# A change to a kernel

A Trainium2 kernel in Tile for eight cores. Each change is traced through the code before it is run; then its result is given, and at the end why.

## The inputs

From the reference program:

~~~python
D_MODEL = 2048
BATCH = 1
SEQ = 512
DEPTH = 1
CONV_WIDTH = D_MODEL // 2
CONV_KERNEL = 31
ATTN_WIDTH = D_MODEL - CONV_WIDTH
N_HEADS = 16
HEAD_DIM = ATTN_WIDTH // N_HEADS
MIX_WIDTH = CONV_WIDTH + ATTN_WIDTH
DILATED_PATTERNS = ((128, 1), (512, 4), (2048, 16))
SPLITS = (CONV_WIDTH, CONV_WIDTH, CONV_WIDTH, ATTN_WIDTH, ATTN_WIDTH, ATTN_WIDTH, ATTN_WIDTH)
IN_WIDTH = sum(SPLITS)
SPLIT_POINTS = tuple(int(i) for i in np.cumsum(SPLITS)[:-1])
RMS_EPS = 1e-6
LN_EPS = 1e-5
MASK_VALUE = -1e30
kernel_name = "hybrid_conformer_conv_dilated_attn"
_drawn_inputs = setup_float32
def setup_float32(seed: int = 0) -> dict:
    key = jax.random.key(0)
    ks = jax.random.split(key, 13)
    f32 = jnp.float32
    nrm = lambda k, shape, scale: jax.random.normal(k, shape, f32) * scale
    return {
        "x": nrm(ks[0], (BATCH, SEQ, D_MODEL), 1.0),
        "norm_g": 1.0 + nrm(ks[1], (DEPTH, D_MODEL), 0.02),
        "w_in": nrm(ks[2], (DEPTH, D_MODEL, IN_WIDTH), D_MODEL ** -0.5),
        "conv_w": nrm(ks[3], (DEPTH, CONV_KERNEL, CONV_WIDTH), CONV_KERNEL ** -0.5),
        "conv_b": nrm(ks[4], (DEPTH, CONV_WIDTH), 0.01),
        "conv_norm_g": 1.0 + nrm(ks[5], (DEPTH, CONV_WIDTH), 0.02),
        "conv_norm_b": nrm(ks[6], (DEPTH, CONV_WIDTH), 0.01),
        "conv_pw_w": nrm(ks[7], (DEPTH, CONV_WIDTH, CONV_WIDTH), CONV_WIDTH ** -0.5),
        "conv_pw_b": nrm(ks[8], (DEPTH, CONV_WIDTH), 0.01),
        "q_norm_g": 1.0 + nrm(ks[9], (DEPTH, HEAD_DIM), 0.02),
        "k_norm_g": 1.0 + nrm(ks[10], (DEPTH, HEAD_DIM), 0.02),
        "w_out": nrm(ks[11], (DEPTH, MIX_WIDTH, D_MODEL), MIX_WIDTH ** -0.5),
    }
def setup_float32(seed=0):
    import zlib
    import numpy as np
    out = dict(_drawn_inputs(seed))
    spreads = {}
    factors = {'norm_g': 6.809,
     'conv_b': 36.335,
     'conv_norm_g': 33.959,
     'conv_norm_b': 64.0,
     'conv_pw_b': 52.396,
     'q_norm_g': 8.0,
     'k_norm_g': 8.0}
    for name, (base, spread) in spreads.items():
        noise = np.random.default_rng([zlib.crc32(name.encode()), seed]).standard_normal(out[name].shape)
        drawn = base * np.exp(spread * noise) if base else spread * noise
        out[name] = jnp.asarray(drawn.astype(out[name].dtype))
    for name, factor in factors.items():
        out[name] = (out[name] * factor).astype(out[name].dtype)
    return out
def setup_inputs():
    return {k: jnp.asarray(v).astype(jnp.bfloat16) for k, v in setup_float32(0).items()}
~~~

## The kernel

This version passes the check below.

~~~python
import ml_dtypes
import numpy as np
from concourse import mybir
import concourse.bass as bass
from concourse.kernels.custom_comms.operand import get_peer_info
from concourse.libnrt import PhysicalAddress, logical_to_physical_core_id
BF = mybir.dt.bfloat16
F32 = mybir.dt.float32
ACT = mybir.ActivationFunctionType
ALU = mybir.AluOpType
GROUPS = [list(range(8))]
ORDER = (
    "val1:P: glu1:P: zv:D: bg10:P: zg:D: tg:A: bg11:P: up:D: ag10:P: us32:D: us12:A: us21:D: us23:D: us01:A: us13:D: "
    "ag11:P: us30:D: us33:D: us20:A: us31:D: us00:D: us02:A: us10:D: q00:P:4 q03:P: us03:D: us22:D: us11:D: zsb:D: "
    "conv:P:5 zsa:D: ttb:A: tta:A: sga:D: q01:P: cv:D: bc_sga:P: q02:P: sgb:D: bc_c:P: q20:P:6 q23:P: sq0:A: red0:D: "
    "q21:P: m20:D: rp0:P: mu:P:7 q22:P: dd:D: q30:P:0 q33:P: zk0:D: dsq:A: zn0:D: sq2:A: T0:P:1 var:P:2 qkT0:A: "
    "q10:P:3 q13:P: ve:D: red2:D: lr:P: m22:D: q11:P: rp2:P: lrb:D: lrp:P:5 S0:P:74 q12:P: l1:D: q31:P: mx00:D: "
    "sq1:A: l2:P: mx01:D: zk2:A: q32:P: red1:D: ex00:A: v00:P:1 m21:D: zn2:D: ex01:A: v01:P: rp1:P: rl00:D: sq3:A: "
    "dl00:D: rl01:D: T2:P:2 dl01:D: P00:P:5 vt0:A: v10:P:7 red3:D: zk1:A: l3:D: P01:P:4 v20:P:6 qkT2:A: m23:D: "
    "zn1:D: tl:A: v21:P: pt00:A: T1:P:1 pt01:A: v11:P: un:D: qkT1:A: O0:P:2 S1:P:35 vt1:D: S2:P:41 yb0:D: pw0:P:7 "
    "mx11:D: bc_yb0:P: rp3:P: mx20:D: ex11:A: pw1:P: mx21:D: ex20:A: pw2:P:2 rl11:D: mx10:D: pw3:P: ex21:A: y10:D: "
    "v30:P:5 ya0:D: ex10:A: y11:D: bc_ya0:P: v31:P: ya1:D: pob0:P:4 zn3:D: vt3:A: bc_ya1:P: zk3:D: dl11:D: rl20:D: "
    "rl10:D: T3:P:1 dl10:D: P11:P:3 dl20:D: qkT3:A: P10:P:7 rl21:D: P20:P:2 dl21:D: pt11:A: S3:P:50 pt10:A: "
    "poa00:P:4 pt20:A: mx31:D: poa30:P:1 mx30:D: ex31:A: P21:P:3 O1:P:7 poa01:P:4 ex30:A: rl31:D: poa11:P:2 dl31:D: "
    "fin0:D: pt21:A: P31:P:0 yb1:D: bc_o0:P: rl30:D: poa10:P:2 bc_yb1:P: dl30:D: pt31:A: vt2:D: P30:P:5 O2:P:4 "
    "pt30:A: poa20:P:3 yb2:D: bc_yb2:P: O3:P:7 pob1:P:2 yb3:D: bc_yb3:P: poa21:P:3 fin1:D: pob2:P:3 bc_o1:P: "
    "poa31:P:1 fin2:D: pob3:P:1 bc_o2:P: fin3:D: bc_o3:P:"
).split()
def input_shard_spec():
    all8 = ("core_a", "core_b", "hbm")
    return {
        "x": (None, None, all8),
        "norm_g": (None, all8),
        "conv_w": (None, None, all8),
        "conv_b": (None, all8),
        "w_out": (None, None, all8),
    }
def _mask_table():
    i = np.arange(128)[:, None]
    xx = np.arange(512)[None, :]
    d = i + 384 - xx
    c = ((d >= 0) & (d <= 128)).astype(np.float64)
    c += (d >= 0) & (d % 4 == 0)
    c += (d >= 0) & (d % 16 == 0)
    return np.where(c > 0, -np.log(np.maximum(c, 1.0)), 1e30).astype(np.float32)
def kernel(tc, ins, outs):
    nc = tc.nc
    x = ins["x"][0]
    w_in = ins["w_in"][0].rearrange("(r k p) (s c) -> p k r s c", k=2, p=128, s=7)
    out = outs[0][0]
    mask_d = nc.inline_tensor(_mask_table(), name="mask_tab")
    with tc.sbuf_pool(name="sb", bufs=1) as sb, tc.psum_pool(name="ps", bufs=1) as ps:
        def T(shape, dt, name):
            return sb.tile(shape, dt, name=name)
        def PK(shape, name, bank):
            return ps.tile(shape, F32, name=name, tag=f"k{bank}")
        def after(inst, dep):
            tc.add_manual_dep(inst.ins, dep.ins.name,
                              mybir.DependencyInfo(mybir.DependencyClass.Sync, mybir.DependencyReason.DATA))
            return inst
        h_all = [[T([128, 8, 256], BF, f"h_all{kt}{th}") for th in range(2)] for kt in range(2)]
        ss_all = T([128, 8, 4], F32, "ss_all")
        c_all = T([128, 8, 64], BF, "c_all")
        sga_all = T([128, 8, 64], BF, "sga_all")
        yb_all = [T([128, 8, 128], BF, f"yb_all{b}") for b in range(4)]
        ya_all = [T([128, 4, 8, 64], BF, f"ya_all{i}") for i in range(2)]
        o_all = [h_all[0][0], h_all[0][1], h_all[1][0], h_all[1][1]]
        shared = [t[:] for t in (*h_all[0], *h_all[1], ss_all, c_all, sga_all, *yb_all, *ya_all)]
        x_t = T([128, 4, 256], BF, "x_t")
        ident = T([128, 128], BF, "ident")
        identf_t = T([128, 160], F32, "identf_t")
        stage_g = T([2, 128], BF, "stage_g")
        stage_c = T([32, 128], BF, "stage_c")
        stage = T([32, 128], BF, "stage")
        g2 = T([128, 2, 64], BF, "g2")
        w_val, w_glu, w_bg, w_ag = (T([128, 2, 8, 128], BF, f"w_{n}") for n in ("val", "glu", "bg", "ag"))
        w_qkv = T([128, 2, 8, 384], BF, "w_qkv")
        w_pw = T([128, 8, 1024], BF, "w_pw")
        w_o = T([128, 16, 256], BF, "w_o")
        mask = T([128, 512], F32, "mask")
        warm = T([128, 512], BF, "warm")
        nc.vector.memset(ident[:], 0.0)
        nc.vector.memset(warm[:], 0.0)
        neghalf = T([128, 8], F32, "neghalf")
        nc.vector.memset(neghalf[:], -0.5)
        with tc.collective(replica_groups=GROUPS, shared_outs=shared, sems=20) as cc, tc.manual_schedule():
            sem_i = [0]
            done, done_o = cc.sems[18:20]
            bc_inc = nc.gpsimd.remote_dma_broadcast_local_sem_inc
            held = []
            def bcast(dst, src, **kw):
                s = cc.sems[sem_i[0]]
                sem_i[0] += 1
                inc = cc.remote_dma_broadcast_einops(dst, src, remote_sem=s, local_sem=done, **kw)
                if held:
                    cc.wait_inc(done, bc_inc, acquire_for_writing=[held.pop()])
                held.append(src)
                cc.wait_inc(s, inc, acquire=[dst])
            pid = nc.sync.partition_id()
            for hf in range(2):
                nc.scalar.dma_start(out=x_t[:, 2 * hf:2 * hf + 2, :],
                                    in_=x[hf * 256:(hf + 1) * 256, :].rearrange("(t p) c -> p t c", p=128))
            nc.scalar.dma_start(out=stage_g[:], in_=ins["norm_g"][0].rearrange("(r c) -> r c", c=128))
            nc.gpsimd.affine_select(out=ident[:], in_=ident[:], compare_op=ALU.not_equal, fill=1.0, base=0,
                                    pattern=[[-1, 128]], channel_multiplier=1)
            act_first = T([128, 8], F32, "act_first")
            nc.scalar.activation(act_first[:], neghalf[:], ACT.Tanh)
            nc.vector.memset(stage_c[:], 0.0)
            onesk = T([128, 128], BF, "onesk")
            nc.vector.memset(onesk[:], 1.0 / 1024.0)
            up = T([128, 546], BF, "up")
            nc.vector.memset(up[:, 0:32], 0.0)
            nc.vector.memset(up[:, 544:546], 0.0)
            def load_w(dst, s, kt, dep=None, r0=0, r1=8):
                i = nc.sync.dma_start(out=dst, in_=w_in[:, kt, r0:r1, s, bass.ds(pid * 128, 128)])
                if dep is not None:
                    after(i, dep)
                return i
            load_w(w_val[:, 0], 0, 0)
            load_w(w_glu[:, 0, 0:4], 1, 0, None, 0, 4)
            identf = identf_t[:, 0:128]
            rep32 = identf_t[:, 128:160]
            nc.vector.tensor_copy(identf, ident[:])
            nc.vector.tensor_reduce(rep32, ident[:].rearrange("p (s m) -> p m s", s=4), mybir.AxisListType.X, ALU.add)
            def warmup(n):
                wp = PK([128, 512], "wp", 0)
                for i in range(n):
                    nc.tensor.matmul(wp[:], warm[:, 0:128], warm[:], start=True, stop=True)
            warmup(5)
            gps = PK([128, 2], "gps", 3)
            gv = T([128, 2], F32, "gv")
            hps = {}
            hs = {}
            def transp(kt, th):
                hp = hps[kt, th] = PK([128, 256], f"hp{kt}{th}", (4, 5, 6, 7)[2 * kt + th])
                for j in range(2):
                    nc.tensor.matmul(hp[:, j * 128:(j + 1) * 128], x_t[:, 2 * th + j, kt * 128:(kt + 1) * 128], ident[:],
                                     start=True, stop=True)
            def h_evict(kt, th, eng):
                h_ = hs[kt, th] = T([128, 256], BF, f"hs{kt}{th}")
                if eng == "v":
                    i = nc.vector.tensor_scalar(h_[:], hps[kt, th][:], gv[:, kt:kt + 1], None, ALU.mult)
                else:
                    i = nc.scalar.activation(h_[:], hps[kt, th][:], ACT.Identity, scale=gv[:, kt:kt + 1])
                return i
            def h_send(kt, th):
                bcast(h_all[kt][th][:], hs[kt, th][:], repeat="R p t -> S p R t")
                return cc.last_trigger
            transp(0, 0)
            nc.tensor.matmul(gps[:], stage_g[:], ident[0:2, 0:2], start=True, stop=True)
            nc.vector.tensor_copy(gv[:], gps[:])
            transp(0, 1)
            h_evict(0, 0, "v")
            h_send(0, 0)
            e01 = h_evict(0, 1, "s")
            h_send(0, 1)
            load_w(w_glu[:, 0, 4:8], 1, 0, e01, 4, 8)
            for r0 in (0, 4):
                load_w(w_bg[:, 0, r0:r0 + 4], 6, 0, None, r0, r0 + 4)
            load_w(w_ag[:, 0], 2, 0)
            load_w(w_val[:, 1], 0, 1)
            nc.sync.dma_start(out=stage_c[0:31, :], in_=ins["conv_w"][0])
            row = 0
            rows = {}
            for nm, n in (("conv_norm_g", 8), ("conv_norm_b", 8), ("conv_pw_b", 8), ("conv_b", 1)):
                nc.sync.dma_start(out=stage[row:row + n, :], in_=ins[nm][0].rearrange("(r c) -> r c", c=128))
                rows[nm] = (row, row + n)
                row += n
            nrow = row
            transp(1, 0)
            transp(1, 1)
            ssp = T([128, 4], F32, "ssp")
            junk = T([128, 256], F32, "junk")
            for t in range(4):
                nc.scalar.activation(junk[:], x_t[:, t, :], ACT.Square, accum_out=ssp[:, t:t + 1])
            bcast(ss_all[:], ssp[:], repeat="R p t -> S p R t")
            warmup(7)
            def proj(z, w, kt, ths=(0, 1), rs=range(8)):
                i = None
                for th in ths:
                    for r in rs:
                        i = nc.tensor.matmul(z[:, th * 256:(th + 1) * 256], w[:, kt, r, :], h_all[kt][th][:, r, :],
                                             start=(kt == 0 and th == 0 and r == 0), stop=(kt == 1 and r == 7),
                                             skip_group_check=True)
                return i
            z_val = PK([128, 512], "z_val", 0)
            z_glu = PK([128, 512], "z_glu", 1)
            z_bg = PK([128, 512], "z_bg", 2)
            z_ag = PK([128, 512], "z_ag", 3)
            m0 = proj(z_val, w_val, 0, (0,), range(1))
            for r in range(1, 8):
                nc.tensor.matmul(z_val[:, 0:256], w_val[:, 0, r, :], h_all[0][0][:, r, :], start=False, stop=False,
                                 skip_group_check=True)
            after(h_evict(1, 0, "v"), m0)
            h_send(1, 0)
            e11 = h_evict(1, 1, "v")
            h_send(1, 1)
            load_w(w_glu[:, 1, 0:4], 1, 1, e11, 0, 4)
            load_w(w_glu[:, 1, 4:8], 1, 1, None, 4, 8)
            load_w(w_bg[:, 1], 6, 1)
            load_w(w_ag[:, 1], 2, 1)
            for kt in range(2):
                for r0 in (0, 4):
                    for sec in range(2):
                        load_w(w_qkv[:, kt, r0:r0 + 4, sec * 128:(sec + 1) * 128], 3 + sec, kt, None, r0, r0 + 4)
            for j, nm in enumerate(("q_norm_g", "k_norm_g")):
                nc.sync.dma_start(out=g2[:, j, :], in_=ins[nm][0:1, :].broadcast_to([128, 64]))
            for kt in range(2):
                load_w(w_qkv[:, kt, :, 256:384], 5, kt)
            proj(z_glu, w_glu, 0, (0,), range(4))
            proj(z_val, w_val, 0, (1,))
            proj(z_glu, w_glu, 0, (1,), range(4))
            proj(z_glu, w_glu, 0, (0, 1), range(4, 8))
            msx = T([128, 4], F32, "msx")
            nc.vector.tensor_reduce(msx[:], ss_all[:].rearrange("p r t -> p t r"), mybir.AxisListType.X, ALU.add)
            nc.vector.tensor_scalar(msx[:], msx[:], 1.0 / 2048.0, 1e-6, ALU.mult, ALU.add)
            rstd = T([128, 4], F32, "rstd")
            nc.gpsimd.tensor_tensor(rstd[:], msx[:], neghalf[:, 0:4], ALU.pow)
            epsx = T([128, 4], F32, "epsx")
            nc.vector.tensor_scalar(epsx[:], msx[:], 1e-6, None, ALU.mult)
            for rs in (range(4), range(4, 8)):
                proj(z_bg, w_bg, 0, rs=rs)
            vecs = T([128, 32], F32, "vecs")
            def V(nm):
                a, b = rows[nm]
                return vecs[:, a:b]
            cw = T([128, 32], F32, "cw")
            proj(z_ag, w_ag, 0)
            rb_hi, rb_lo = T([128, 4], BF, "rb_hi"), T([128, 4], BF, "rb_lo")
            nc.vector.tensor_copy(rb_hi[:], rstd[:])
            nc.vector.tensor_tensor(rb_lo[:], rstd[:], rb_hi[:], ALU.subtract)
            rb4 = T([128, 2, 4, 128], BF, "rb4")
            for i, r_ in enumerate((rb_hi, rb_lo)):
                nc.vector.tensor_copy(rb4[:, i], r_[:].unsqueeze(2).broadcast_to([128, 4, 128]))
            rps = PK([128, 512], "rps", 5)
            for b in range(4):
                for i in range(2):
                    nc.tensor.matmul(rps[:, b * 128:(b + 1) * 128], rb4[:, i, b, :], ident[:], start=(i == 0), stop=(i == 1))
            rbc = T([128, 512], F32, "rbc")
            nc.scalar.activation(rbc[:], rps[:], ACT.Copy)
            dw = T([128, 32, 32], BF, "dw")
            gqk = T([128, 64], F32, "gqk")
            def small():
                vecs_ps = PK([128, 32], "vecs_ps", 6)
                nc.tensor.matmul(vecs_ps[:, 0:nrow], stage[0:nrow, :], ident[0:nrow, 0:nrow], start=True, stop=True)
                cwp = PK([128, 4, 8], "cwp", 7)
                for s in range(4):
                    for g in range(4):
                        nc.tensor.matmul(cwp[32 * s:32 * s + 32, g, :], stage_c[:, 32 * g:32 * g + 32], ident[0:32, 8 * s:8 * s + 8],
                                         start=True, stop=True)
                nc.vector.tensor_copy(vecs[:, 0:nrow], vecs_ps[:, 0:nrow])
                nc.vector.tensor_copy(cw[:], cwp[:].rearrange("p g j -> p (g j)"))
                nc.vector.tensor_tensor(dw[:], cw[:].unsqueeze(2).broadcast_to([128, 32, 32]),
                                        rep32.unsqueeze(1).broadcast_to([128, 32, 32]), ALU.mult)
            fl = lambda t: t[:].rearrange("p s t -> p (s t)")
            bc = lambda nm: V(nm).unsqueeze(2).broadcast_to([128, 8, 64])
            t_ = {}
            act = nc.scalar.activation
            dve = nc.vector
            def copy(eng, dst, src):
                if eng == "A":
                    return act(dst, src, ACT.Copy)
                return dve.tensor_copy(dst, src)
            def SB(name, shape, dt=F32):
                t_[name] = T(shape, dt, name)
                return t_[name][:]
            def PT(name, shape, bank):
                t_[name] = PK(shape, name, bank)
                return t_[name][:]
            up_ = up
            us = T([128, 4, 520], BF, "us")
            vt = T([128, 4, 128], BF, "vt")
            qkT = T([128, 2, 512], BF, "qkT")
            yb = T([128, 512], BF, "yb")
            ya = T([128, 8, 64], BF, "ya")
            y1 = T([128, 8, 64], F32, "y1")
            sga = T([128, 8, 64], BF, "sga")
            oss = [T([128, 256], BF, f"os{t}") for t in range(4)]
            wpv = ins["conv_pw_w"][0].rearrange("(t p) c -> p t c", p=128)
            wov = ins["w_out"][0].rearrange("(t p) c -> p t c", p=128)
            def gate_zs(z, nm):
                dve.tensor_tensor(SB(f"zs{nm}", [128, 512]), z[:], rbc[:], ALU.mult)
            def gate_tt(nm):
                act(SB(f"tt{nm}", [128, 512]), t_[f"zs{nm}"][:], ACT.Tanh, scale=0.5)
            def st_qkv(b, part, banks):
                if part == 0:
                    PT(f"zq{b}", [128, 256], banks[0])
                kt = int(part in (1, 2))
                for r in (range(4) if part < 2 else range(4, 8)):
                    nc.tensor.matmul(t_[f"zq{b}"][:], h_all[kt][b // 2][:, r, (b % 2) * 128:(b % 2) * 128 + 128],
                                     w_qkv[:, kt, r, 0:256], start=(kt == 0 and r == 0), stop=(kt == 1 and r == 7))
            def st_v(b, kt, banks):
                if kt == 0:
                    PT(f"zw{b}", [128, 128], banks[0])
                for r in range(8):
                    nc.tensor.matmul(t_[f"zw{b}"][:], h_all[kt][b // 2][:, r, (b % 2) * 128:(b % 2) * 128 + 128],
                                     w_qkv[:, kt, r, 256:384], start=(kt == 0 and r == 0), stop=(kt == 1 and r == 7))
            def st_us(s_, g, eng):
                copy(eng, us[32 * s_:32 * s_ + 32, g, :], up[32 * g:32 * g + 32, 2 + 8 * s_:522 + 8 * s_])
            def st_conv(bank):
                cps = PT("cps", [128, 512], bank)
                for j in range(8):
                    for g in range(4):
                        nc.tensor.matmul(cps[32 * g:32 * g + 32, :], dw[:, g * 8 + j, :], us[:, g, j:j + 512],
                                         start=(j == 0), stop=(j == 7))
            def st_cv():
                cv = SB("cv", [128, 8, 64], BF)
                i = dve.tensor_scalar(cv.rearrange("p s t -> p (s t)"), t_["cps"][:], 0.5, V("conv_b"), ALU.mult, ALU.add)
                after(nc.sync.dma_start(out=mask[:], in_=mask_d[:, :]), i)
                for q in range(4):
                    nc.sync.dma_start(out=w_pw[:, 2 * q:2 * q + 2, :], in_=wpv[:, 2 * q:2 * q + 2, :])
                nc.sync.dma_start(out=w_o[:, 8:16, :], in_=wov[:, 8:16, :])
                nc.sync.dma_start(out=w_o[:, 0:8, :], in_=wov[:, 0:8, :])
            def st_mu(bank):
                mu = PT("mu", [128, 64], bank)
                for r in range(8):
                    nc.tensor.matmul(mu, onesk[:], c_all[:, r, :], start=(r == 0), stop=(r == 7))
            def st_var(bank):
                var = PT("var", [64, 1], bank)
                for r in range(8):
                    nc.tensor.matmul(var, t_["dsq"][:, r, :], onesk[:, 0:1], start=(r == 0), stop=(r == 7))
            def st_pw(i, banks):
                if i % 2 == 0:
                    PT(f"pwp{i // 2}", [128, 4, 64], banks[0])
                for m in (2 * i, 2 * i + 1):
                    for k in range(8):
                        nc.tensor.matmul(t_[f"pwp{i // 2}"][:, m % 4, :], w_pw[:, k, m * 128:(m + 1) * 128], t_["un"][:, k, :],
                                         start=(k == 0), stop=(k == 7))
            hslice = lambda t, h: t[:, 4 * h:4 * h + 4, :].rearrange("p s t -> p (s t)")
            def st_y1(h):
                dve.scalar_tensor_tensor(y1[:, 4 * h:4 * h + 4, :], t_[f"pwp{h}"][:], 0.5,
                                         V("conv_pw_b")[:, 4 * h:4 * h + 4].unsqueeze(2).broadcast_to([128, 4, 64]),
                                         ALU.mult, ALU.add)
            def st_zn(b):
                z, rp = t_[f"zq{b}"], t_[f"rp{b}"]
                if "gqk" not in t_:
                    t_["gqk"] = gqk
                    dve.scalar_tensor_tensor(gqk[:], g2[:, 0, :], -0.125, g2[:, 1, :], ALU.mult, ALU.mult)
                if f"n{b}" not in t_:
                    SB(f"n{b}", [128, 256], BF)
                for hd in range(2):
                    sl = slice(hd * 64, (hd + 1) * 64)
                    dve.scalar_tensor_tensor(t_[f"n{b}"][:, sl], z[:, sl], rp[:, hd:hd + 1], gqk[:], ALU.mult, ALU.mult)
            def st_zk(b, eng):
                z, rp = t_[f"zq{b}"], t_[f"rp{b}"]
                if f"n{b}" not in t_:
                    SB(f"n{b}", [128, 256], BF)
                n_ = t_[f"n{b}"]
                if eng == "A":
                    for hd in range(2):
                        sl = slice(128 + hd * 64, 128 + (hd + 1) * 64)
                        act(n_[:, sl], z[:, sl], ACT.Identity, scale=rp[:, 2 + hd:3 + hd])
                else:
                    dve.tensor_tensor(n_[:, 128:256].rearrange("p (h d) -> p h d", h=2),
                                      z[:, 128:256].rearrange("p (h d) -> p h d", h=2),
                                      rp[:, 2:4].unsqueeze(2).broadcast_to([128, 2, 64]), ALU.mult)
            def st_T(b, bank):
                tp = PT(f"tp{b}", [128, 2, 128], bank)
                for j in range(2):
                    nc.tensor.matmul(tp[:, j, :], t_[f"n{b}"][:, j * 128:(j + 1) * 128], ident[:], start=True, stop=True)
            def st_S(b, banks):
                for hd in range(2):
                    hs_ = slice(hd * 64, hd * 64 + 64)
                    sp = PT(f"sp{b}{hd}", [128, (b + 1) * 128], banks[hd])
                    nc.tensor.matmul(sp, qkT[hs_, 0, b * 128:(b + 1) * 128], qkT[hs_, 1, 0:(b + 1) * 128], start=True, stop=True)
            def st_mx(b, hd):
                sm = SB(f"sm{b}{hd}", [128, (b + 1) * 128])
                dve.tensor_tensor_reduce(sm, t_[f"sp{b}{hd}"][:], mask[:, (3 - b) * 128:512], 1.0, 3e38, ALU.add, ALU.min,
                                         SB(f"mx{b}{hd}", [128, 1]))
            def st_ex(b, hd):
                act(SB(f"pe{b}{hd}", [128, (b + 1) * 128], BF), t_[f"sm{b}{hd}"][:], ACT.Exp, scale=-1.0,
                    bias=t_[f"mx{b}{hd}"][:], accum_out=SB(f"ls{b}{hd}", [128, 1]))
            def st_P(b, hd, bank):
                pp = PT(f"pp{b}{hd}", [128, (b + 1) * 128], bank)
                for j in range(b + 1):
                    sl = slice(j * 128, (j + 1) * 128)
                    nc.tensor.matmul(pp[:, sl], t_[f"pe{b}{hd}"][:, sl], t_[f"dl{b}{hd}"][:], start=True, stop=True)
            def st_O(b, bank):
                op = PT(f"op{b}", [128, 128], bank)
                for hd in range(2):
                    hs_ = slice(hd * 64, hd * 64 + 64)
                    for j in range(b + 1):
                        nc.tensor.matmul(op[hs_, :], vt[:, j, hs_], t_[f"pt{b}{hd}"][:, j * 128:(j + 1) * 128],
                                         start=(j == 0), stop=(j == b))
            po_n = [0] * 4
            def po_mm(t, lw, banks):
                if po_n[t] == 0:
                    PT(f"po{t}", [128, 256], banks[0])
                for l, w in lw:
                    po_n[t] += 1
                    nc.tensor.matmul(t_[f"po{t}"][:], l, w, start=(po_n[t] == 1), stop=(po_n[t] == 16))
            sent = [0]
            def send(t):
                sem = cc.sems[sem_i[0]]
                sem_i[0] += 1
                sent[0] += 1
                for arm in tc.SwitchCoreId([mybir.EngineType.Pool]):
                    rank = arm.logical % 8
                    pa_of = lambda r: PhysicalAddress.from_phys(
                        logical_to_physical_core_id(arm.logical - rank + r, arm.node_id_4), node_id=arm.node_id_4)
                    root = pa_of(0)
                    mask_of = lambda pa: get_peer_info(pa, root).peer_dma_mask
                    count = lambda pa: bin(mask_of(pa)).count("1")
                    if rank == 0:
                        cc.wait_inc(sem, sum(count(pa_of(r)) for r in range(1, 8)), acquire=[o_all[t][:]])
                    else:
                        cc.remote_dma(o_all[t][:, rank, :], oss[t][:], remote_sem=sem, local_sem=done_o, pid=root.pnc,
                                      routing_id=root.rid, dma_engine_mask=mask_of(arm.pa))
                        if sent[0] == 4:
                            cc.wait_inc(done_o, 4 * count(arm.pa), acquire_for_writing=[o[:] for o in oss],
                                        block_collective=True)
                if sent[0] == 4:
                    cc.wait_inc(done, bc_inc, acquire_for_writing=held, block_collective=True)
                with tc.If(pid == 0):
                    rows = out[t * 128:(t + 1) * 128, :]
                    nc.sync.dma_start(out=rows[:, 0:256], in_=oss[t][:])
                    nc.sync.dma_start(out=rows[:, 256:2048], in_=o_all[t][:, 1:8, :].rearrange("p r c -> p (r c)"))
            def bcq(nm):
                if nm[0] == "o":
                    return send(int(nm[1]))
                if nm == "c":
                    bcast(c_all[:], t_["cv"][:], rearrange="R p S t -> S p R t")
                elif nm == "sga":
                    bcast(sga_all[:], sga[:], rearrange="R p S t -> S p R t")
                elif nm[:2] == "ya":
                    h = int(nm[2])
                    bcast(ya_all[h][:], ya[:, 4 * h:4 * h + 4, :], repeat="R p m t -> S p m R t")
                else:
                    b = int(nm[2])
                    bcast(yb_all[b][:], yb[:, b * 128:(b + 1) * 128], repeat="R p t -> S p R t")
            n_of = lambda b: (b + 1) * 128
            SINGLE = dict(
                val1=lambda: proj(z_val, w_val, 1),
                glu1=lambda: [small()] + [proj(z_glu, w_glu, 1, rs=rs) for rs in (range(4), range(4, 8))],
                zv=lambda: dve.tensor_tensor(SB("zv", [128, 512]), z_val[:], rbc[:], ALU.mult),
                zg=lambda: dve.tensor_tensor(SB("zg", [128, 512]), z_glu[:], rbc[:], ALU.mult),
                tg=lambda: act(SB("tg", [128, 512]), t_["zg"][:], ACT.Tanh, scale=0.5),
                up=lambda: dve.scalar_tensor_tensor(up[:, 32:544], t_["tg"][:], 1.0, t_["zv"][:], ALU.add, ALU.mult),
                cv=st_cv,
                zsb=lambda: gate_zs(z_bg, "b"),
                zsa=lambda: gate_zs(z_ag, "a"),
                ttb=lambda: gate_tt("b"),
                tta=lambda: gate_tt("a"),
                sgb=lambda: dve.scalar_tensor_tensor(SB("sgb", [128, 512]), t_["ttb"][:], 1.0, t_["zsb"][:], ALU.add, ALU.mult),
                sga=lambda: dve.scalar_tensor_tensor(fl(sga), t_["tta"][:], 1.0, t_["zsa"][:], ALU.add, ALU.mult),
                dd=lambda: dve.tensor_tensor(SB("dd", [128, 8, 64]), c_all[:],
                                             t_["mu"][:].unsqueeze(1).broadcast_to([128, 8, 64]), ALU.subtract),
                dsq=lambda: act(SB("dsq", [128, 8, 64], BF), t_["dd"][:], ACT.Square),
                ve=lambda: dve.tensor_scalar(SB("ve", [64, 1]), t_["var"][:], 1e-5, None, ALU.add),
                lr=lambda: nc.gpsimd.tensor_tensor(SB("lr", [64, 1]), t_["ve"][:], neghalf[0:64, 0:1], ALU.pow),
                lrb=lambda: dve.tensor_copy(SB("lrb", [64, 128]), t_["lr"][:].broadcast_to([64, 128])),
                l1=lambda: dve.tensor_tensor(SB("l1", [128, 8, 64]), t_["dd"][:],
                                             t_["lrp"][:].unsqueeze(1).broadcast_to([128, 8, 64]), ALU.mult),
                tl=lambda: act(SB("tl", [128, 8, 64]), t_["l3"][:], ACT.Tanh, scale=0.5),
                un=lambda: dve.scalar_tensor_tensor(SB("un", [128, 8, 64], BF).rearrange("p s t -> p (s t)"), fl(t_["tl"]), 1.0,
                                                    fl(t_["l3"]), ALU.add, ALU.mult),
            )
            def issue(nm, eng, banks):
                f, d = nm.rstrip("0123456789"), [int(c) for c in nm[len(nm.rstrip("0123456789")):]]
                ve = dve if eng == "D" else nc.gpsimd
                if nm.startswith("bc_"):
                    bcq(nm[3:])
                elif nm in SINGLE:
                    SINGLE[nm]()
                elif nm[:3] in ("bg1", "ag1"):
                    proj(*((z_bg, w_bg) if f == "bg" else (z_ag, w_ag)), 1, (d[1],))
                elif nm in ("l2", "l3"):
                    src, g = (t_["l1"], "conv_norm_g") if nm == "l2" else (t_["l2"], "conv_norm_b")
                    ve.tensor_tensor(SB(nm, [128, 8, 64]), src[:], bc(g), ALU.mult if nm == "l2" else ALU.add)
                elif nm[:2] == "y1":
                    st_y1(int(nm[2]))
                elif f == "ya":
                    dve.scalar_tensor_tensor(hslice(ya, d[0]), hslice(y1, d[0]), 0.5, hslice(sga_all, d[0]), ALU.mult, ALU.mult)
                elif f == "q":
                    st_qkv(d[0], d[1], banks)
                elif f == "v":
                    st_v(d[0], d[1], banks)
                elif f == "us":
                    st_us(d[0], d[1], eng)
                elif f == "conv":
                    st_conv(banks[0])
                elif f == "mu":
                    st_mu(banks[0])
                elif f == "var":
                    st_var(banks[0])
                elif f == "lrp":
                    nc.tensor.matmul(PT("lrp", [128, 64], banks[0]), t_["lrb"][:], identf[0:64, 0:64], start=True, stop=True)
                elif f == "pw":
                    st_pw(d[0], banks)
                elif f == "sq":
                    act(SB(f"sqb{d[0]}", [128, 256]), t_[f"zq{d[0]}"][:, 0:256], ACT.Square)
                elif f == "vt":
                    if eng == "A":
                        act(vt[:, d[0], :], t_[f"zw{d[0]}"][:], ACT.Identity, scale=rstd[:, d[0]:d[0] + 1])
                    else:
                        dve.tensor_scalar(vt[:, d[0], :], t_[f"zw{d[0]}"][:], rstd[:, d[0]:d[0] + 1], None, ALU.mult)
                elif f == "red":
                    dve.tensor_reduce(SB(f"msr{d[0]}", [128, 4]), t_[f"sqb{d[0]}"][:].rearrange("p (h d) -> p h d", h=4),
                                      mybir.AxisListType.X, ALU.add)
                elif nm[:2] == "m2":
                    b = int(nm[2])
                    dve.tensor_scalar(SB(f"msb{b}", [128, 4]), t_[f"msr{b}"][:], 1.0 / 64.0, epsx[:, b:b + 1], ALU.mult, ALU.add)
                elif f == "rp":
                    nc.gpsimd.tensor_tensor(SB(nm, [128, 4]), t_[f"msb{d[0]}"][:], neghalf[:, 0:4], ALU.pow)
                elif f == "zn":
                    st_zn(d[0])
                elif f == "zk":
                    st_zk(d[0], eng)
                elif f == "T":
                    st_T(d[0], banks[0])
                elif f == "qkT":
                    copy(eng, qkT[:, :, d[0] * 128:(d[0] + 1) * 128], t_[f"tp{d[0]}"][:])
                elif f == "S":
                    st_S(d[0], banks)
                elif f == "mx":
                    st_mx(*d)
                elif f == "ex":
                    st_ex(*d)
                elif f == "rl":
                    dve.reciprocal(SB(nm, [128, 1]), t_[f"ls{d[0]}{d[1]}"][:])
                elif f == "dl":
                    dve.tensor_scalar(SB(nm, [128, 128], BF), ident[:], t_[f"rl{d[0]}{d[1]}"][:], None, ALU.mult)
                elif f == "P":
                    st_P(*d, banks[0])
                elif f == "pt":
                    copy(eng, SB(nm, [128, n_of(d[0])], BF), t_[f"pp{d[0]}{d[1]}"][:])
                elif f == "O":
                    st_O(d[0], banks[0])
                elif f == "yb":
                    sl = slice(d[0] * 128, (d[0] + 1) * 128)
                    dve.scalar_tensor_tensor(yb[:, sl], t_[f"op{d[0]}"][:], 0.5, t_["sgb"][:, sl], ALU.mult, ALU.mult)
                elif f == "pob":
                    po_mm(d[0], [(yb_all[d[0]][:, r, :], w_o[:, 8 + r, :]) for r in range(8)], banks)
                elif f == "poa":
                    po_mm(d[0], [(ya_all[d[1]][:, m, 2 * d[0]:2 * d[0] + 2, :], w_o[:, 4 * d[1] + m, :]) for m in range(4)], banks)
                elif f == "fin":
                    dve.tensor_tensor(oss[d[0]][:], t_[f"po{d[0]}"][:], x_t[:, d[0], :], ALU.add)
                else:
                    raise ValueError(nm)
            for item in ORDER:
                nm, eng, bk = item.split(":")
                issue(nm, eng, [int(c) for c in bk])
~~~

## The check

Each version is built for the chip and then run in the instruction-level simulator with its race detector on. The run must end, and the outputs must be finite and agree with the reference within bounds. A version can fail by a data race, a semaphore race, a deadlock, NaN or inf, wrong values, a read of memory that it has not written, or a refusal by the build. The simulator fills memory that was never written with NaN and refuses most reads of bytes that still belong to an earlier tile. Tile gives a tile its slot at its first write; tiles of one tag take their slots in the order in which the code first writes them, while other ready work may be reordered; a deadlock over slots is found when the kernel is built.

## Change 1, to the kernel above

~~~diff
--- before.py
+++ after.py
@@ -10,21 +10,21 @@
 ALU = mybir.AluOpType
 GROUPS = [list(range(8))]
 ORDER = (
-    "val1:P: glu1:P: zv:D: bg10:P: zg:D: tg:A: bg11:P: up:D: ag10:P: us32:D: us12:A: us21:D: us23:D: us01:A: us13:D: "
-    "ag11:P: us30:D: us33:D: us20:A: us31:D: us00:D: us02:A: us10:D: q00:P:4 q03:P: us03:D: us22:D: us11:D: zsb:D: "
-    "conv:P:5 zsa:D: ttb:A: tta:A: sga:D: q01:P: cv:D: bc_sga:P: q02:P: sgb:D: bc_c:P: q20:P:6 q23:P: sq0:A: red0:D: "
-    "q21:P: m20:D: rp0:P: mu:P:7 q22:P: dd:D: q30:P:0 q33:P: zk0:D: dsq:A: zn0:D: sq2:A: T0:P:1 var:P:2 qkT0:A: "
-    "q10:P:3 q13:P: ve:D: red2:D: lr:P: m22:D: q11:P: rp2:P: lrb:D: lrp:P:5 S0:P:74 q12:P: l1:D: q31:P: mx00:D: "
-    "sq1:A: l2:P: mx01:D: zk2:A: q32:P: red1:D: ex00:A: v00:P:1 m21:D: zn2:D: ex01:A: v01:P: rp1:P: rl00:D: sq3:A: "
-    "dl00:D: rl01:D: T2:P:2 dl01:D: P00:P:5 vt0:A: v10:P:7 red3:D: zk1:A: l3:D: P01:P:4 v20:P:6 qkT2:A: m23:D: "
-    "zn1:D: tl:A: v21:P: pt00:A: T1:P:1 pt01:A: v11:P: un:D: qkT1:A: O0:P:2 S1:P:35 vt1:D: S2:P:41 yb0:D: pw0:P:7 "
-    "mx11:D: bc_yb0:P: rp3:P: mx20:D: ex11:A: pw1:P: mx21:D: ex20:A: pw2:P:2 rl11:D: mx10:D: pw3:P: ex21:A: y10:D: "
-    "v30:P:5 ya0:D: ex10:A: y11:D: bc_ya0:P: v31:P: ya1:D: pob0:P:4 zn3:D: vt3:A: bc_ya1:P: zk3:D: dl11:D: rl20:D: "
-    "rl10:D: T3:P:1 dl10:D: P11:P:3 dl20:D: qkT3:A: P10:P:7 rl21:D: P20:P:2 dl21:D: pt11:A: S3:P:50 pt10:A: "
-    "poa00:P:4 pt20:A: mx31:D: poa30:P:1 mx30:D: ex31:A: P21:P:3 O1:P:7 poa01:P:4 ex30:A: rl31:D: poa11:P:2 dl31:D: "
-    "fin0:D: pt21:A: P31:P:0 yb1:D: bc_o0:P: rl30:D: poa10:P:2 bc_yb1:P: dl30:D: pt31:A: vt2:D: P30:P:5 O2:P:4 "
-    "pt30:A: poa20:P:3 yb2:D: bc_yb2:P: O3:P:7 pob1:P:2 yb3:D: bc_yb3:P: poa21:P:3 fin1:D: pob2:P:3 bc_o1:P: "
-    "poa31:P:1 fin2:D: pob3:P:1 bc_o2:P: fin3:D: bc_o3:P:"
+    "val1:P: glu1:P: zv:D: bg10:P: zg:D: tg:A: bg11:P: up:D: ag10:P: us00:D: us31:A: us33:D: us23:D: us12:A: us10:D: "
+    "ag11:P: us02:D: us03:D: us20:A: us01:D: us13:D: us32:A: us21:D: q00:P:4 q03:P: us30:D: us22:D: us11:D: zsb:D: "
+    "conv:P:5 zsa:D: ttb:A: tta:A: sga:D: q10:P:6 q13:P: cv:D: bc_c:P: q11:P: q12:P: q01:P: sq1:A: q02:P: red1:D: "
+    "mu:P:7 m21:D: sq0:A: q20:P:0 q23:P: rp1:P: dd:D: red0:D: dsq:A: q21:P: bc_sga:P: m20:D: zn1:D: q22:P: rp0:P: "
+    "zk1:D: sgb:D: var:P:1 sq2:A: T1:P:2 v00:P:3 ve:D: zn0:D: qkT1:A: lr:P: v01:P: zk0:D: lrb:D: T0:P:5 lrp:P:7 "
+    "vt0:A: v30:P:6 qkT0:A: l1:D: S0:P:12 S1:P:43 q30:P:5 q33:P: mx01:D: l2:P: mx00:D: ex01:A: mx11:D: ex00:A: "
+    "mx10:D: q31:P: rl01:D: ex10:A: dl01:D: red2:D: l3:P: q32:P: ex11:A: m22:D: v20:P:7 rl00:D: dl00:D: sq3:A: "
+    "rl11:D: v21:P: dl11:D: rp2:P: red3:D: tl:A: P00:P:2 P01:P:1 m23:D: P11:P:3 vt2:A: v31:P: un:D: pt00:A: rp3:P: "
+    "pt01:A: pt11:A: zk2:D: pw0:P:4 zn2:D: vt3:D: O0:P:7 zn3:D: T2:P:2 pw1:P: yb0:D: zk3:A: qkT2:D: pw2:P:1 "
+    "bc_yb0:P: y10:D: T3:P:3 S2:P:06 ya0:D: pw3:P: qkT3:A: mx20:D: bc_ya0:P: S3:P:72 mx21:D: v10:P:5 ex20:A: y11:D: "
+    "v11:P: ex21:A: mx31:D: pob0:P:4 mx30:D: ex31:A: rl10:D: dl10:D: poa00:P:4 ex30:A: ya1:D: rl20:D: poa30:P:3 "
+    "bc_ya1:P: dl20:D: vt1:A: rl31:D: dl31:D: P10:P:0 rl30:D: P20:P:6 dl30:D: pt10:A: P31:P:1 rl21:D: pt20:A: "
+    "dl21:D: P30:P:2 pt31:A: P21:P:7 O1:P:5 poa20:P:0 pt30:A: yb1:D: pt21:A: poa10:P:6 bc_yb1:P: O3:P:1 O2:P:5 "
+    "yb3:D: poa01:P:4 yb2:D: bc_yb3:P: poa11:P:6 bc_yb2:P: fin0:D: pob1:P:6 bc_o0:P: poa31:P:3 fin1:D: pob3:P:3 "
+    "bc_o1:P: pob2:P:0 fin3:D: bc_o3:P: poa21:P:0 fin2:D: bc_o2:P:"
 ).split()
 def input_shard_spec():
     all8 = ("core_a", "core_b", "hbm")
@@ -64,8 +64,8 @@
         sga_all = T([128, 8, 64], BF, "sga_all")
         yb_all = [T([128, 8, 128], BF, f"yb_all{b}") for b in range(4)]
         ya_all = [T([128, 4, 8, 64], BF, f"ya_all{i}") for i in range(2)]
-        o_all = [h_all[0][0], h_all[0][1], h_all[1][0], h_all[1][1]]
-        shared = [t[:] for t in (*h_all[0], *h_all[1], ss_all, c_all, sga_all, *yb_all, *ya_all)]
+        o_all = [T([128, 8, 256], BF, f"o_all{t}") for t in range(4)]
+        shared = [t[:] for t in (*h_all[0], *h_all[1], ss_all, c_all, sga_all, *yb_all, *ya_all, *o_all)]
         x_t = T([128, 4, 256], BF, "x_t")
         ident = T([128, 128], BF, "ident")
         identf_t = T([128, 160], F32, "identf_t")
~~~

### Trace

1. The diff, in order.
 - Hunk 1 replaces `ORDER`. It changes the sequence of us, q, v, T, S, P, O, po and bc items, and the banks k0 to k7. `l3` moves from D to P; zk1 stays D, zk2 moves A to D, zk3 D to A; vt1, vt2, vt3 and qkT2 swap engines; bc_c now precedes bc_sga, and the tail sends o0, o1, o3, o2.
 - Hunk 2 replaces the aliases `o_all = [h_all[0][0], ...]` by four tiles `T([128, 8, 256], BF, f"o_all{t}")`.
 - Hunk 3 appends `*o_all` to `shared`.

2. Is there space for o_all? Each tile takes 8*256*2 = 4096 bytes per partition, so 16384 are added. The old shared tiles total 34944. The tiles from `x_t` to `neghalf` total 60320, of which the weights are 16384 + 12288 + 16384 + 8192. The later explicit tiles come to about 25596 and the `SB` tiles to about 59176. The new sum is 196420 bytes, plus about 1 KiB of padding on small tiles. The Trainium skill's SBUF page gives about 208 KiB usable, which is 212992. More than 10 KiB remain.

3. Who writes o_all before it is read? On core 0, `cc.wait_inc(sem, sum(count(pa_of(r)) for r in range(1, 8)), acquire=[o_all[t][:]])` follows seven remote writes into `o_all[t][:, rank, :]`, ranks 1 to 7. The read is `o_all[t][:, 1:8, :]`, under `tc.If(pid == 0)`. Column 0 is never written, and it is never read: `rows[:, 0:256]` comes from `oss[t]`. On other cores the read does not execute. The new tiles stand in `shared`, as `c_all` does, which is also first filled by peers. The old need for core 0 to have finished reading h_all disappears, because the bytes are now separate.

4. Are all items present, with producers first? The us items are 00,31,33,23,12,10,02,03,20,01,13,32,21,30,22,11: sixteen, all ahead of conv. q blocks run 00,03,01,02; 10,13,11,12; 20,23,21,22; 30,33,31,32. In `st_qkv` part 0 starts (kt=0, r=0) and part 2 stops (kt=1, r=7), so each group begins and ends properly. sq0 to sq3 each follow their part 2. Each chain red, m2, rp, zn/zk, T, qkT runs forward; zk3 precedes T3. First use of `gqk` is zn1, which computes it. For b=2, zk2 comes first and creates `n2`; the guard `if f"n{b}" not in t_` covers it.

5. Bank walk, first part: every tag has one slot, so it is enough that the last reader of the old tile stands before the new tile's first write.
 - k4: hp00 to zq0 (q00); zk0 after zn0 ends it; then sp10.
 - k5: rps read by `rbc`, then cps; cv ends it; then tp0; qkT0 ends it; then zq3 at q30.
 - k6: vecs_ps copied in `small`, then zq1; zk1 is its last reader; then zw3 at v30.
 - k7: cwp, mu (dd reads), lrp (l1 reads), zw2 at v20 (vt2 reads), op0.
 - k0: z_val (zv), zq2 at q20 (sq2, zk2, zn2), sp20.
 - k1: z_glu (zg), var (ve), sp00 (mx00), pp01 (pt01), pwp1 at pw2.
 - k2: z_bg (zsb), tp1 (qkT1), sp01 (mx01), pp00 (pt00), tp2 (qkT2), sp31.
 - k3: z_ag (zsa), zw0 (vt0), sp11 (mx11), pp11 (pt11), tp3.
 In each case the reader is printed before the successor.

6. Bank walk, end.
 - k4: mx10 frees sp10 before pw0; y10 frees pwp0 before pob0 opens po0.
 - k5: zk3 is the last reader of zq3, v10 follows; vt1 frees zw1 before O1; yb1 frees op1 before O2.
 - k6: vt3 frees zw3 before S2; mx21 frees sp21 before P20; pt20 before poa10 opens po1.
 - k7: yb0 frees op0 before S3; mx30 frees sp30 before P21, which has no successor.
 - k0: mx20, then P10; pt10, then poa20 opens po2.
 - k1: y11 after pw3, then P31; pt31, then O3.
 - k2: mx31, then P30, the last.
 - k3: qkT3, then poa30 opens po3.
 No tile waits for a release that a later item must give.

7. Do the po groups reach 16 before fin? po0: pob0 8, poa00 4, poa01 4, then fin0. po1: poa10 4, poa11 4, pob1 8, then fin1. po3: poa30 4, poa31 4, pob3 8, then fin3. po2: poa20 4, pob2 8, poa21 4, then fin2. `po_n[t] == 1` and `== 16` mark first and last wherever the blocks fall. Each group owns its bank, so no other first_mm clears its bits. Operands: bc_ya0 precedes every poa?0, bc_ya1 every poa?1, and bc_yb1, bc_yb3, bc_yb2 precede their pob.

8. Attention inputs. P00 and P01 follow dl00, dl01; P11 follows dl11; P10, P20, P31, P30, P21 follow their dl. O0 follows vt0, pt00, pt01. O1 needs vt0, vt1, pt10, pt11: vt1 on A is printed before P10. O3 and O2 come after all four vt items and their pt items. S2 follows qkT0 to qkT2, and S3 follows qkT3.

9. Is `l3` legal on GpSimd? It computes l2 + `V("conv_norm_b")`, both SBUF fp32, into SBUF; no PSUM operand. The Trainium skill's GPSIMD page warns that consecutive Pool instructions are no barrier between cores; here l2 and l3 use the same partitions, and Tile adds the dependency. zk2 and zk3 swap between two engines that both read PSUM; `zk` on A uses a per-partition scale. rp and lr remain on GpSimd with SBUF operands.

10. Semaphores. h_send takes 4, ss 1, bc items 8, sends 4: indices 0 to 16, below `done` at 18 and `done_o` at 19. Each bcast has its own remote semaphore. The swap of c and sga keeps both as the two `rearrange` broadcasts of equal size, and every core runs the same order. `held` carries one source: c is waited after sga is triggered, and so on; yb2 is last and is taken in `if sent[0] == 4`, now at o2. All bcasts precede bc_o0, so nothing is appended after that final wait. The count `4 * count(arm.pa)` still matches four sends.

11. Could a source be overwritten in flight? yb3 and yb2 are written while bc_yb1's source is held, but that is columns 128:256 against 384:512 and 256:384. ya1 writes the second half of `ya` while bc_ya0 reads the first. `oss[t]` is written once each.

12. Weighing: no failing step was found. The riskiest new access is the remote write into the fresh o_all tiles on core 0; it is closed by listing them in `shared` and by `acquire=[o_all[t][:]]`, with the read limited to 1:8. The single-slot bank reuse closes at every transition. The forecast is that the version passes.

Verdict before the run: it passes the check (chance of passing: 88 in 100).

### Result

The version passed the check.

## Why change 1 passed

A near version failed with a data race:

~~~text
concourse.bass_interp.WorkerRaceCondition: Worker process crashed during simulation: 1 (exit code 1)
Worker 1 raised bass_rust.RaceCondition: Multi-core race on h_all00_100: prior op issued by core 0, current op issued by core 2 (detected on core 0)
WRITE(h_all00_100) without proper synchronization with prior op READ(h_all00_100) which is core 0 PE instruction #846, but this WRITE is only synchronized with core 0 PE instructions through #841.
Prior Instruction I-4243 :  PE Ldweights in=[dt.bfloat16@h_all00_100_set+640:[[2048, 128], [1, 128]]] tile_size=(128, 128) tile_position=(0, 0)  layer=timed_kernel
[cut]
~~~

From that version to this one:

~~~diff
--- before.py
+++ after.py
@@ -65,6 +65,6 @@
         yb_all = [T([128, 8, 128], BF, f"yb_all{b}") for b in range(4)]
         ya_all = [T([128, 4, 8, 64], BF, f"ya_all{i}") for i in range(2)]
-        o_all = [h_all[0][0], h_all[0][1], h_all[1][0], h_all[1][1]]
-        shared = [t[:] for t in (*h_all[0], *h_all[1], ss_all, c_all, sga_all, *yb_all, *ya_all)]
+        o_all = [T([128, 8, 256], BF, f"o_all{t}") for t in range(4)]
+        shared = [t[:] for t in (*h_all[0], *h_all[1], ss_all, c_all, sga_all, *yb_all, *ya_all, *o_all)]
         x_t = T([128, 4, 256], BF, "x_t")
         ident = T([128, 128], BF, "ident")
~~~

Peers write `o_all` on core 0 as soon as their own `fin` allows, so reuse of `h_all` bytes is safe only if core 0's last read precedes something the sender has received.

In this `ORDER`, `v10` comes after `S3`. A peer's `fin0` needs `pob0`, `poa00` and `poa01`, hence core 0's `bc_ya1`. `ya1` waits for `y11` and, in DVE order, for `mx31` and `mx30`, so for `S3`. It does not wait for `v10`.

The near version kept `o_all = [h_all[0][0], ...]`. There core 2's write hit a PE Ldweights of `h_all00` at +640, which is 2*256+128: r = 2, b = 1, kt = 0, so `v10`: the only other such read, in `q10`, comes before `S3`, which the write is ordered after. With one Ldweights and one matmul per product, #841 is the last of `S3` and #846 is r = 2 of `v10`.

`o_all = [T([128, 8, 256], BF, f"o_all{t}") for t in range(4)]` separates the bytes; `shared` lists them. The deciding rule, from the message: a peer's write must be ordered after the owner's last read.

The older kernel could alias because `v10` stood before `pw0`, so `y11` and `ya1` came after it; `v30` and `v31` preceded `O1`, which feeds `bc_yb1`, needed by the sends into their bytes.

On a chip. No chip run of this version is shown, and a pass in the simulator leaves that open.

The trace in hindsight. Step 3 decided it: "The old need for core 0 to have finished reading h_all disappears". It did not trace that the late `v10` breaks the aliasing.

Step 1 says "zk1 stays D": the old string has `zk1:A:`, the new one `zk1:D:`. It also says "Hunk 3 appends"; the printed diff has two hunks, and the second holds both edits.

Step 10 says "c is waited after sga is triggered": that `wait_inc` only declares the count and executes nothing; later writes of the source wait.

Step 2's sum recounts to 196420 bytes. The pass settles that space suffices and that the bank sequence builds.

To carry over. When a reordering moves a read of a buffer whose bytes peers later write, follow what the sender has received from the owner and check that it depends on that last read, or that the bytes are separate.
